# A change to a kernel

A Trainium2 kernel in raw Bass. Each change is traced through the code before it is run; then its result is given, and at the end why.

## The inputs

From the reference program:

~~~python
D_MODEL = 1024
BATCH = 1
SEQ = 512
DEPTH = 2
N_META = 16
BLOCK_Q = 128
MIX_WIDTH = D_MODEL // 2
V_HEAD_DIM = 64
MLA_HEADS = MIX_WIDTH // V_HEAD_DIM
QK_NOPE_DIM = 64
QK_ROPE_DIM = 32
QK_HEAD_DIM = QK_NOPE_DIM + QK_ROPE_DIM
Q_LORA_RANK = 3 * D_MODEL // 8
KV_LORA_RANK = D_MODEL // 4
ROPE_BASE = 10000.0
CONV_WIDTH = MIX_WIDTH
CONV_K = 3
S5_WIDTH = MIX_WIDTH
S5_GROUP = 16
S5_GROUPS = S5_WIDTH // S5_GROUP
S5_STATE = 64
N_BRANCH = 3
D_FF = 128 * ((8 * D_MODEL // 3 + 127) // 128)
ALPHA = (2.0 * DEPTH) ** 0.25
BETA = (8.0 * DEPTH) ** -0.25
LN_EPS = 1e-5
RMS_EPS = 1e-6
IN_SPLITS = (Q_LORA_RANK, KV_LORA_RANK, QK_ROPE_DIM, CONV_WIDTH, CONV_WIDTH, CONV_WIDTH, S5_WIDTH, N_BRANCH * D_MODEL)
D_IN = sum(IN_SPLITS)
kernel_name = "hybrid_mla_shortconv_s5_deepnorm_macaron"
~~~

The reference program's inputs, by name, type and shape:

~~~text
x: float32 [1, 512, 1024]
meta: float32 [16, 1024]
ffn1_w_gate: float32 [2, 1024, 2816]
ffn1_w_up: float32 [2, 1024, 2816]
ffn1_w_down: float32 [2, 2816, 1024]
ln1_g: float32 [2, 1024]
ln1_b: float32 [2, 1024]
w_in: float32 [2, 1024, 5792]
mla_q_norm_g: float32 [2, 384]
mla_w_uq: float32 [2, 384, 768]
mla_kv_norm_g: float32 [2, 256]
mla_w_ukv: float32 [2, 256, 1024]
mla_w_o: float32 [2, 512, 1024]
conv_w: float32 [2, 3, 512]
conv_b: float32 [2, 512]
conv_w_out: float32 [2, 512, 1024]
s5_a_re: float32 [2, 32, 64]
s5_a_im: float32 [2, 32, 64]
s5_log_dt: float32 [2, 32]
s5_b_re: float32 [2, 32, 64, 16]
s5_b_im: float32 [2, 32, 64, 16]
s5_c_re: float32 [2, 32, 16, 64]
s5_c_im: float32 [2, 32, 16, 64]
s5_d: float32 [2, 32, 16]
s5_w_glu: float32 [2, 512, 512]
s5_b_glu: float32 [2, 512]
s5_w_out: float32 [2, 512, 1024]
w_o: float32 [2, 1024, 1024]
ln2_g: float32 [2, 1024]
ln2_b: float32 [2, 1024]
ffn2_w_gate: float32 [2, 1024, 2816]
ffn2_w_up: float32 [2, 1024, 2816]
ffn2_w_down: float32 [2, 2816, 1024]
ln3_g: float32 [2, 1024]
ln3_b: float32 [2, 1024]
~~~

## The kernel

This version passes the check below. Parts that the changes do not touch are left out, as marked.

~~~python
import numpy as np
import concourse.bass as bass
from concourse import mybir
from contextlib import ExitStack
P = 128
D_MODEL, SEQ, DEPTH, N_META = 1024, 512, 2, 16
L = SEQ + N_META
HALF = L // 2
TB = 3
TOK = HALF // TB
SUM_AT = 272
MIX = D_MODEL // 2
HEADS, NOPE, ROPE, VDIM = 8, 64, 32, 64
# ... lines 14 to 20 left out
KD, NF, MT = D_MODEL // P, D_FF // P, MIX // P
TC = 8
# ... lines 23 to 25 left out
QT = [(i * P, min(P, L - i * P)) for i in range((L + P - 1) // P)]
NQ = len(QT)
# ... lines 28 to 36 left out
SLOTS = 4
RAW = 2
STATES_AT = 8
AHEAD = SLOTS - 1
PARTS = [(0, 6), (6, 8), (14, 8)]
PART_AT = [sum(2 * nf + KD for _, nf in PARTS[:n]) for n in range(len(PARTS))]
FFN_CH = 2 * NF + len(PARTS) * KD
WHOLE = KD // 2
# ... lines 45 to 50 stand in the diff
B_CONV = B_M1 + N_M1
B_V = B_CONV + 3 * MT
B_GLU = B_V + 2
B_HEAD = B_GLU + MT
B_MERGE = B_HEAD + 4 * HEADS
B_WO = B_MERGE + 4 * KD
B_FFN2 = B_WO + KD
CH = B_FFN2 + FFN_CH
# ... lines 59 to 80 left out
        self.eng, self.sem, self.base, self.per_layer = eng, sem, layer * per_layer, per_layer
# ... lines 82 to 99 left out
def build(nc, t):
# ... lines 101 to 104 left out
    with ctx:
        UNIT = L * 4
        base = (nc.sbuf_base + 31) // 32 * 32
        ctx.enter_context(nc.sbuf_tensor("arena", [P, ARENA_WORDS], f32))
# ... lines 109 to 118 left out
        xh, _ = new("x_hi", [P, KD, L], f32r)
# ... lines 120 to 126 left out
        U = lambda k: m0 + k * UNIT
        stat, stat_off = new("stat", [P, 5, L])
        ident, _ = new("ident", [P, P])
        ones, _ = new("ones", [P, P])
# ... lines 131 to 143 left out
        tok_tmp, _ = new("token_tmp", [P, 2, TB])
# ... lines 145 to 174 left out
        yh = at("s5_y_hi", [P, MT, L], f32r, U(41))
        yl = at("s5_y_lo", [P, MT, L], f32r, U(45))
# ... lines 177 to 182 left out
        slf = at("s5_rest", [P, MT, L], f32, U(28))
        ol = at("att_lo", [P, MT, L], f32r, U(32))
        olf = at("att_rest", [P, MT, L], f32, U(32))
        V = at("v", [P, NQ, HEADS * VDIM], f32, U(36))
        PT = at("probs_T", [P, NQ, L], f32, U(41))
# ... lines 188 to 190 left out
        vb = at("v_head", [P, 2, NQ, VDIM], f32, stat_off + 3 * UNIT)
# ... lines 192 to 196 left out
        ps = ctx.enter_context(nc.psum_tensor("ps", [P, 8, 512], f32))
        pair = lambda k: ps[:, 2 * k:2 * k + 2, 0:HALF]
        two = lambda ap: ap.rearrange("p (h t) -> p h t", h=2)
        HALVES = [slice(0, HALF), slice(HALF, L)]
        def sem(name):
            return ctx.enter_context(nc.semaphore(name))
        w_loaded = [sem(f"w_loaded{s}") for s in range(RAW)]
        w_rounded, w_split, chunk_done = sem("w_rounded"), sem("w_split"), sem("chunk_done")
        const_in, out_written = sem("const_in"), sem("out_written")
        x_ready = [sem("x_ready_a"), sem("x_ready_b")]
# ... lines 207 to 213 stand in the diff
        z_taken, ln_sums, ln_stat = sem("z_taken"), sem("ln_sums"), sem("ln_stat")
        ln_square = sem("ln_square")
# ... lines 216 to 226 left out
            sem("lat_ready"))
        k_zero, k_ready, k_taken, y_ready, y_taken, gelu_done, yh_done, y_split = (
# ... lines 229 to 235 stand in the diff
        s_split, o_split = sem("s_split"), sem("o_split")
        s_done, nb_ready, p_exp, p_ready, t_done, pt_done, pv_done, o_done = (
            sem("s_done"), sem("nb_ready"), sem("p_exp"), sem("p_ready"), sem("t_done"), sem("pt_done"),
# ... lines 239 to 245 stand in the diff
            eng.sem_inc(passed, 1)
        def loop(eng, start, end):
            eng.sem_inc(passed, 1)
            return eng.Fori(start, end)
        def takes_at(l, which, part):
            return l * TAKES + (0, FFN_TAKES, FFN_TAKES + WHOLE)[which] + part * KD
        def done_at(l, c):
            return l * CH + (c + 1 + SLOTS)
        @block.sync
        def _(sp):
            def load(l, c, it_chunks, ncols, src, k):
                wait_apart(sp, w_split, l * CH + it_chunks + (c + 1))
                dst = w_raw[:, c % RAW, 0:ncols].rearrange("p (k m) -> p k m", k=k)
                sp.dma_start(dst, src).then_inc(w_loaded[c % RAW], 16)
            def rows(w, l, r0, nk, c0, nm):
                return w[ds(l, 1), r0:r0 + nk * P, ds(c0, nm)].rearrange("a (k p) m -> p (a k) m", p=P)
            def load_q(l, c, it_chunks, h):
                wait_apart(sp, w_split, l * CH + it_chunks + (c + 1))
                dst = w_raw[:, c % RAW, 0:3 * P].rearrange("p (k m) -> p k m", k=3)
                uq, rot = t["mla_w_uq"], ROPE // 2
                sp.dma_start(dst[:, :, 0:QKD], rows(uq, l, 0, 3, h * QKD, QKD)).then_inc(w_loaded[c % RAW], 16)
# ... lines 267 to 269 left out
            def load_kr(l, c):
                wait_apart(sp, w_split, l * CH + (c + 1))
                dst = w_raw[:, c % RAW, 0:8 * P].rearrange("p (k m) -> p k m", k=KD)
                w_in, rot, at_ = t["w_in"], ROPE // 2, KR_AT + ROPE
                sp.dma_start(dst[:, :, 0:at_], rows(w_in, l, 0, KD, C_KR - KR_AT, at_)).then_inc(w_loaded[c % RAW], 16)
# ... lines 275 to 277 left out
            def ffn(l, b0, wg, wu, wd):
                for (f0, nf), at_ in zip(PARTS, PART_AT):
                    bu, bd = b0 + at_, b0 + at_ + 2 * nf
                    with sp.Fori(0, nf // 2) as i:
                        for j in range(2):
                            for n, w in enumerate((wg, wu)):
                                load(l, bu + 2 * j + n, i * 4, 8 * P, rows(w, l, 0, KD, (i * 2 + (f0 + j)) * P, P), KD)
# ... lines 285 to 291 stand in the diff
                for n, c0 in enumerate([C_U + P * k for k in range(MT)] + [P * k for k in range(5)]):
                    load(l, B_M1 + n, 0, 8 * P, rows(w_in, l, 0, KD, c0, P), KD)
# ... lines 294 to 297 left out
                w_v = t["mla_w_ukv"].rearrange("l r (h s d) -> l r h s d", h=HEADS, s=2)
# ... lines 299 to 323 left out
            for h, t0 in enumerate((N_META, HALF)):
                t1 = (h + 1) * HALF
                for k in range(KD):
                    sp.wait_ge(ln_out[h], (DEPTH - 1 if h == 0 else 3 * DEPTH - 1) * KD + k + 1)
                    sp.dma_start(t["out"][k * P:(k + 1) * P, t0 - N_META:t1 - N_META], z[:, k, t0:t1]).then_inc(out_written, 16)
            sp.wait_ge(out_written, 32 * KD)
        @block.gpsimd
        def _(pool):
# ... lines 332 to 357 left out
            pool.sem_inc(w_split, RAW)
# ... lines 359 to 375 left out
        def _(pe):
            pe.sem_inc(chunk_done, SLOTS)
            pe.sem_inc(t_done, 2)
# ... lines 379 to 382 left out
            def product(out, c, k0, hi, lo, n_tiles, first, last, m=P, at=0, split=None, halves=(0, 1), behind_first=None):
                s = c % SLOTS
                for n, (w, x) in enumerate(((w_hi, hi), (w_hi, lo), (w_lo, hi))):
# ... lines 386 to 389 left out
                    for k in range(n_tiles):
                        cols = slice((at + k) * m, (at + k + 1) * m)
                        for h in halves:
                            ins = nc.tensor.matmul(out[0:m, h], w[:, s, cols], x[:, k0 + k, HALVES[h]],
                                                   start=first and k == 0 and n == 0,
                                                   stop=last and k == n_tiles - 1 and n == 2)
                return ins
            def by_tiles(l, outs, c, hi, lo, ready, n0, nk=KD, halves=(0, 1), free=(), at_tile=None, then=None):
                for k in range(nk):
                    if k == at_tile:
                        then()
# ... lines 401 to 407 stand in the diff
                        for n, (w, x) in enumerate(((w_hi, hi), (w_hi, lo), (w_lo, hi))):
                            if k == 0 and n == 2:
                                split_ready(l, c + j)
                            for h in halves:
                                ins = nc.tensor.matmul(out[:, h], w[:, (c + j) % SLOTS, k * P:(k + 1) * P],
                                                       x[:, k, HALVES[h]],
                                                       start=k == 0 and n == 0, stop=k == nk - 1 and n == 2)
                        if k == nk - 1 and 1 in halves:
                            ins.then_inc(chunk_done, 1)
            def first_products(l, c, x0, n):
                by_tiles(l, [pair(0), pair(1)], c, xh, xl, x_ready[0], x0, halves=(0,),
                         free=[(z_half[1], n * 4 + (7 + j)) for j in range(2)], at_tile=KD - 2,
# ... lines 420 to 427 left out
                for j in (2, 3):
                    product(pair(j), c + j, 0, xh, xl, KD, True, True, halves=(1,)).then_inc(chunk_done, 1)
# ... lines 430 to 433 left out
            def layer_norm_first(l, which):
                n = l * 3 + which
                pe.wait_ge(ln_sums, n * 3 + 2)
                sum_over_features(stat[:, 1], pair(2)).then_inc(ln_stat, 1)
# ... lines 438 to 458 left out
            def last_tiles(l, which, c, hi, lo, nk):
                n = l * 3 + which
                t0 = takes_at(l, which, (len(PARTS) - 1) * (which != 1))
                for h in range(2):
                    for d in range(WHOLE, KD):
# ... lines 464 to 479 left out
                        ins.then_inc(half_done if h == 0 else chunk_done, 1)
# ... lines 481 to 484 left out
            def ffn(l, b0, w):
                x0 = l * 24 + w * 16
                for part, ((f0, nf), at_) in enumerate(zip(PARTS, PART_AT)):
                    bu, bd = b0 + at_, b0 + at_ + 2 * nf
                    n0 = (l * 2 + w) * NF + f0
                    t0 = takes_at(l, 2 * w, part)
                    if part == 0:
                        pe.wait_ge(silu_done, n0 + 2)
                        pe.wait_ge(hid_done, n0 + 2)
# ... lines 494 to 496 left out
                    with loop(pe, 1 if part == 0 else 0, nf // 2) as i:
                        for j in range(2):
                            c = bu + 2 * j
                            rounded(l, c, i * 4)
                            pe.wait_ge(silu_done, n0 + i * 2 + (j + 1))
                            product(pair(2 * j), c, 0, xh, xl, KD, True, True, split=(l, c, i * 4)).then_inc(chunk_done, 1)
                            rounded(l, c + 1, i * 4)
                            pe.wait_ge(z_taken, t0 + 2)
                            pe.wait_ge(hid_done, n0 + i * 2 + (j + 1))
                            product(pair(2 * j + 1), c + 1, 0, xh, xl, KD, True, True, split=(l, c + 1, i * 4)).then_inc(chunk_done, 1)
                    pe.wait_ge(silu_done, n0 + (nf + 1))
                    def down(d, at_loop, hid):
                        c = bd + d
                        pe.wait_ge(z_taken, t0 + at_loop + (d + 1))
                        if hid:
                            split_ready(l, c, at_loop)
                            pe.wait_ge(hid_done, n0 + (nf + 1))
# ... lines 514 to 516 left out
                        else:
                            rounded(l, c, at_loop)
                            product(pair(d % 2), c, 0, gh, gl, nf, True, True, split=(l, c, at_loop)).then_inc(chunk_done, 1)
# ... lines 520 to 527 left out
                    else:
                        pe.wait_ge(silu_done, n0 + (nf + 2))
# ... lines 530 to 544 left out
            def m1(l):
                pe.wait_ge(m1_taken, l * (N_M1 - 1) + SLOTS)
                first_products(l, B_M1, l * 24 + 8, l * 3)
                for n in range(SLOTS, N_M1):
# ... lines 549 to 555 left out
                    product(pair(n % 4), c, 0, xh, xl, KD, True, True, split=(l, c)).then_inc(chunk_done, 1)
# ... lines 557 to 569 left out
            def latent_sums(l):
                for n in range(2):
                    pe.wait_ge(rms_sums, l * 2 + (n + 1))
                    pe.wait_ge(f_taken, l * MT + (3 + n))
                    sum_over_features(stat[:, 3 + n], pair(2 + n)).then_inc(rms_stat, 1)
            def conv(l):
                for n in range(3 * MT):
# ... lines 577 to 588 left out
                    product(pair(CONV_PAIR[n]), c, 0, xh, xl, KD, True, True, split=(l, c)).then_inc(chunk_done, 1)
# ... lines 590 to 602 left out
            def s5_outputs(l):
# ... lines 604 to 606 left out
                for m in range(MT):
# ... lines 608 to 610 left out
                    for j in range(TC):
                        for bank, (lo, up) in enumerate(((0, 4), (4, 8))):
# ... lines 613 to 615 left out
                            nc.tensor.matmul(ps[:, a + bank, (s0 - lo) * NC:4 * NC], K[:, m, j, :],
                                             ug[:, s0 - j:up - j, m, :], start=j == 0, stop=False,
                                             skip_group_check=True)
                    for s in range(TC):
                        for ri in range(2):
                            for q in range(4):
                                p = 4 * m + q
                                ins = nc.tensor.matmul(
                                    ps[32 * q:32 * q + 32, a + s // 4, (s % 4) * NC:(s % 4 + 1) * NC],
                                    cl[:, s, ri, p * 32:(p + 1) * 32], X[:, ri, p, :],
# ... lines 626 to 633 stand in the diff
                pe.wait_ge(conv_taken, l * 3 * MT + 3 * MT)
                for k in range(2):
                    c = B_V + k
                    s = c % SLOTS
                    split_ready(l, c)
# ... lines 639 to 647 stand in the diff
                    split_ready(l, c, i * 8)
                    pe.wait_ge(conv_sig, l * HEADS + i * 2 + b)
                    product(pair(3 - b), c, 0, cqh, cql, 3, True, True).then_inc(chunk_done, 1)
                def make_k(i, b):
                    c = B_HEAD + 4 * b + 1
                    split_ready(l, c, i * 8)
                    pe.wait_ge(conv_mul, l * HEADS + i * 2 + b)
                    product(pair(2 + b), c, 0, kvh3, kvl3, 2, True, True).then_inc(chunk_done, 1)
# ... lines 656 to 660 left out
                def branch(i, b, part):
                    c = B_HEAD + 4 * b + 3
                    if part == 0:
                        split_ready(l, c, i * 8)
                        pe.wait_ge(o_done, l * HEADS + i * 2 + b)
                    return product(pair(3 - b), c, 2 * part, zh, zl, 2, part == 0, part == 1, at=2 * part)
                def scores(h0, b, j):
                    q0, nq = QT[j]
                    if j == 0:
                        pe.wait_ge(q_ready, h0 + (b + 1))
                        pe.wait_ge(k_copied, h0 + (b + 1))
                    if j < NQ - 1:
                        ins = nc.tensor.matmul(ps[:, j % 2, 0:q0 + P], qT[0:QKD, b, q0:q0 + nq],
                                               kT[0:QKD, b, 0:q0 + P], start=True, stop=True)
                    else:
                        for h in range(2):
                            ins = nc.tensor.matmul(ps[0:nq, h, 0:HALF], qT[0:QKD, b, q0:q0 + nq],
                                                   kT[0:QKD, b, h * HALF:(h + 1) * HALF], start=True, stop=True)
                    ins.then_inc(s_done, 1)
                def transposes(h0, b, j):
                    q0, nq = QT[j]
                    buf = (NQ * b + j) % 2
                    wait_apart(pe, p_ready, (h0 + b) * NQ + (j + 1))
                    wait_apart(pe, pt_done, (h0 + b) * NQ + (j + 1))
                    for k in range(j + 1):
                        k0, nk = QT[k]
                        if nk == P:
                            ins = nc.tensor.transpose(ps[:, 2 + buf, k * nq:(k + 1) * nq],
                                                      pr[0:nq, buf, k0:k0 + P], ident[0:nq, 0:nq])
                        else:
                            ins = nc.tensor.matmul(ps[0:nk, 2 + buf, k * nq:(k + 1) * nq],
# ... lines 692 to 715 stand in the diff
                    transposes(h0, b, 0)
                    scores(h0, b, 2)
                    transposes(h0, b, 1)
                    scores(h0, b, 3)
                    gate(i, b, 1).then_inc(chunk_done, 1)
                    transposes(h0, b, 2)
                    branch(i, b, 0)
# ... lines 723 to 740 stand in the diff
                with loop(pe, 0, HEADS // 2 - 1) as i:
                    head(i, 0, i)
                    head(i, 1, i + 1)
# ... lines 744 to 751 stand in the diff
                            n = 2 * b + r
# ... lines 753 to 758 stand in the diff
                            if b == 0:
                                pe.wait_ge((s_split, o_split)[r], l * MT + MT)
                            product(pair(2 * (n % 2) + 1), c + 1, 0, yhi, ylo, MT, True, True, split=(l, c + 1, i * 8)).then_inc(chunk_done, 1)
            def w_o(l):
                pe.wait_ge(merge_mul, l * 2 * KD + (2 * KD + 1))
                by_tiles(l, [pair(0), pair(1)], B_WO, mh, ml, mix_done, l * KD)
                layer_norm_first(l, 1)
                for d in range(2, WHOLE):
                    c = B_WO + d
                    rounded(l, c)
                    pe.wait_ge(z_taken, takes_at(l, 1, 0) + (d + 1))
# ... lines 770 to 775 stand in the diff
                conv(l)
                s5_outputs(l)
# ... lines 778 to 787 left out
        def _(act):
            def ACTV(out, in_, f=ACT.Copy, **kw):
                return nc.scalar.activation(out, in_, f, **kw)
            def round_ahead(l, c, per4=0, i=None, times=1):
                c += AHEAD
                if isinstance(i, int):
                    c, i = c + i * per4 * SLOTS, None
                n = max(COLS[c % CH], COLS[(c + (times - 1) * per4 * SLOTS) % CH])
                v, free = l * (CH // RAW) + (c // RAW + 1), l * CH + (c + 1)
                if i is not None:
                    v, free = v + i * (per4 * SLOTS // RAW), free + i * (per4 * SLOTS)
                act.wait_ge(chunk_done, free)
                act.wait_ge(w_loaded[c % RAW], v * 16)
                ACTV(w_hi[:, c % SLOTS, 0:n], w_raw[:, c % RAW, 0:n]).then_inc(w_rounded, 1)
# ... lines 802 to 814 left out
            def norm_tile(l, which, k, h):
# ... lines 816 to 822 left out
                ACTV(z[:, k, HALVES[1]], z[:, k, HALVES[1]], ACT.Identity, bias=par[:, col:col + 1]).then_inc(ln_out[1], 1)
                act.wait_ge(ln_out[1], n * KD + (k + 1))
                ACTV(xh[:, k, HALVES[1]], z[:, k, HALVES[1]]).then_inc(ln_hi, 1)
# ... lines 826 to 852 left out
            def ffn(l, b0, w):
                def gate(part, i, j, ahead=True):
# ... lines 855 to 858 left out
                    if isinstance(i, int):
                        act.wait_ge(chunk_done, done_at(l, c + 4 * i))
                        dst = glf[:, 2 * i + j]
                    else:
                        act.wait_ge(chunk_done, done_at(l, c) + i * 4)
                        dst = glf[:, ds(i * 2 + j, 1)].rearrange("p a t -> p (a t)")
                    ACTV(two(dst), pair(2 * j), ACT.Silu).then_inc(silu_done, 1)
                    round_ahead(l, c + 1, 1, i, nf // 2)
                gate(0, 0, 0, ahead=False)
                if w == 0:
                    act.wait_ge(s5p_in, l * 16 + 16)
                    ACTV(s5p[:, 2], s5p[:, 2], ACT.Exp).then_inc(dt_done, 1)
                gate(0, 0, 1)
                if w == 0:
# ... lines 873 to 875 left out
                    ACTV(s5p[:, 7], s5p[:, 4], ACT.Sin, scale=0.5).then_inc(trig_done, 1)
# ... lines 877 to 892 left out
            def take_turned(l, n):
                act.wait_ge(lf_turned, l * 8 + (n + 1))
                ACTV(lfT[:, n % 2, 4 * (n // 2):4 * (n // 2) + 4],
                     ps[:, 4 + n % 4, :].rearrange("p (q n) -> p q n", q=4)).then_inc(lf_taken, 1)
            def take_toeplitz(l):
                wait_apart(act, k_zero, l + 1)
                for m in range(MT):
                    act.wait_ge(k_ready, l * MT + (m + 1))
                    for q in range(4):
                        r = slice(32 * q, 32 * q + 32)
                        ACTV(K[r, m, :, r], ps[r, 2 + m, 0:TC * 32].rearrange("p (j o) -> p j o", j=TC)).then_inc(k_taken, 1)
            act.sem_inc(silu_done, 2)
# ... lines 905 to 916 stand in the diff
                act.wait_ge(x_ready[1], l * 24 + 8)
                act.dma_start(par[:], t["par"][ds(l, 1)].rearrange("a p c -> (a p) c")).then_inc(par_in, 16)
# ... lines 919 to 922 left out
                for n in range(N_M1):
# ... lines 924 to 936 left out
                    act.wait_ge(chunk_done, done_at(l, c))
# ... lines 938 to 943 left out
                    elif n < MT + 3:
                        ACTV(two(cqf[:, n - MT]), src).then_inc(m1_taken, 1)
                    else:
                        ACTV(two(kvf[:, n - MT - 3]), src).then_inc(m1_taken, 1)
                act.wait_ge(rms_taken, l + 1)
                ACTV(stat[:, 3:5], stat[:, 3:5], ACT.Sqrt).then_inc(rms_sd, 1)
# ... lines 950 to 953 left out
                for m in range(MT):
                    act.wait_ge(y_taken, l * MT + (m + 1))
                    ACTV(ug[:, :, m], ug[:, :, m], ACT.Gelu_apprx_tanh).then_inc(gelu_done, 1)
                act.wait_ge(kr_done, l + 1)
                for b in range(2):
                    ins = ACTV(kT[64:96, b], kr[64:96])
# ... lines 960 to 978 stand in the diff
                    ACTV(two(qT[0:NOPE, b]), pair(3 - b)[0:NOPE]).then_inc(q_copied, 1)
                def take_k(i, b):
                    c = B_HEAD + 4 * b + 1
                    act.wait_ge(chunk_done, done_at(l, c) + i * 8)
                    ACTV(two(kT[0:NOPE, b]), pair(2 + b)[0:NOPE]).then_inc(k_copied, 1)
                def take_v(i, b):
                    ACTV(vb[:, b], V[:, :, ds((i * 2 + b) * VDIM, VDIM)]).then_inc(vb_done, 1)
                def take_gate(i, b):
                    act.wait_ge(chunk_done, done_at(l, B_HEAD + 4 * b + 2) + i * 8)
                    act.wait_ge(conv_mul, l * HEADS + i * 2 + b)
                    ACTV(two(stat[:, 0]), pair(2 + b), ACT.Tanh, scale=0.5).then_inc(conv_sig, 1)
                def exps(i, b, j):
                    n, buf = (l * HEADS + i * 2 + b) * NQ + (j + 1), (NQ * b + j) % 2
                    q0, nq = QT[j]
# ... lines 993 to 999 left out
                def copy_t(i, b, j):
                    n, bank = (l * HEADS + i * 2 + b) * NQ + (j + 3), 2 + (NQ * b + j) % 2
                    q0, nq = QT[j]
# ... lines 1003 to 1009 left out
                    ins.then_inc(pt_done, 1)
                def take_o(i, b):
                    wait_apart(act, pv_done, l * HEADS + i * 2 + (b + 1))
                    ACTV(olf[64 * b:64 * b + 64, ds(i, 1)].rearrange("p a (h t) -> p (a h) t", h=2),
                         pair(2 + b)[64 * b:64 * b + 64]).then_inc(o_done, 1)
                def head(i, b, i_next, swapped=None):
# ... lines 1016 to 1031 left out
                    if i_next is not None:
                        take_k(i_next, 1 - b)
                        take_v(i_next, 1 - b)
                        round_ahead(l, B_HEAD + 4 * (1 - b), 2, i_next)
                        if swapped is not None:
                            act.wait_ge(w_swapped, swapped)
                        round_ahead(l, B_HEAD + 4 * (1 - b) + 1, 2, i_next)
                    take_o(i, b)
                round_ahead(l, B_HEAD)
                take_q(0, 0)
# ... lines 1042 to 1047 stand in the diff
                    head(i, 0, i, l * SWAPPED + (i * 2 + 4) * 32)
                    head(i, 1, i + 1, l * SWAPPED + (i * 2 + 5) * 32)
                head(HEADS // 2 - 1, 0, HEADS // 2 - 1)
                head(HEADS // 2 - 1, 1, None)
                with act.Fori(0, KD // 2) as i:
                    for n in range(4):
                        c = B_MERGE + 2 * n
                        round_ahead(l, c, 2, i, KD // 2)
                        act.wait_ge(chunk_done, done_at(l, c) + i * 8)
                        act.wait_ge(merge_mul, l * 2 * KD + i * 4 + (n + 1))
                        ACTV(two(stat[:, n % 2]), pair(2 * (n % 2)), ACT.Tanh, scale=0.5).then_inc(gate_sig, 1)
# ... lines 1059 to 1062 left out
        def _(dve):
            tt, ts, stt = nc.vector.tensor_tensor, nc.vector.tensor_scalar, nc.vector.scalar_tensor_tensor
# ... lines 1065 to 1071 left out
            def layer_norm(l, which, st, scale, bd):
                n = l * 3 + which
                t0 = takes_at(l, which, (len(PARTS) - 1) * (which != 1))
                def take(k):
                    dve.wait_ge(chunk_done, done_at(l, bd + k))
# ... lines 1077 to 1083 left out
                def take_half(k, h):
                    if h == 0:
                        dve.wait_ge(half_done, n * 4 + (k - 3))
                    else:
                        dve.wait_ge(chunk_done, done_at(l, bd + k))
# ... lines 1089 to 1122 left out
                def tail(h):
# ... lines 1124 to 1133 left out
                    ts(v_, v_, LN_EPS / ALPHA ** 2, None, ADD).then_inc(ln_var, 1)
# ... lines 1135 to 1166 left out
            def layer_norm_shift():
                tt(stat[:, 1], z[:, 0], z[:, 1], ADD).then_inc(ln_sums, 1)
            def ffn(l, b0, w, st):
                for part, ((f0, nf), at_) in enumerate(zip(PARTS, PART_AT)):
                    bu, bd = b0 + at_, b0 + at_ + 2 * nf
                    t0 = takes_at(l, 2 * w, part)
                    for f in range(nf):
                        n0 = (l * 2 + w) * NF + f0 + f
                        dve.wait_ge(silu_done, n0 + 3)
                        dve.wait_ge(chunk_done, done_at(l, bu + 2 * f + 1))
# ... lines 1177 to 1181 left out
                        if w == 1 and part == 0:
                            for k in ((f,), (f, f + 2))[f >= 4]:
                                tt(z[:, k, HALVES[0]], xhf[:, k, HALVES[0]], xlf[:, k, HALVES[0]], ADD)
                        if part == len(PARTS) - 1 and f == nf - 2:
                            layer_norm_shift()
                    if part == len(PARTS) - 1:
                        break
                    for d in range(KD):
                        dve.wait_ge(chunk_done, done_at(l, bd + d))
                        ins = stt(two(z[:, d]), pair(d % 2), 0.5 / ALPHA, two(z[:, d]), MUL, ADD)
# ... lines 1192 to 1197 stand in the diff
                    (s5_angles, s5_turn, s5_coefficients)[f](l, st)
                if part == 0 and f >= 3:
                    in_step(l, f - 3, st)
                if part == 1:
                    if f < 5:
# ... lines 1203 to 1215 stand in the diff
                dve.wait_ge(dt_done, l + 1)
                tt(q(3), q(2), q(0), MUL)
                st.done(tt(q(4), q(2), q(1), MUL))
                st.done(ts(q(5), q(4), TWO_PI_INV, ROUND, MUL, ADD))
                st.done(ts(q(5), q(5), ROUND, None, SUB))
                for c in (PI_A, PI_B, PI_C):
                    st.done(stt(q(4), q(5), -c, q(4), MUL, ADD))
                ts(q(4), q(4), SIN_MAX, -SIN_MAX, ALU.min, ALU.max).then_inc(trig_in, 1)
# ... lines 1224 to 1276 left out
            def in_step(l, j, st):
# ... lines 1278 to 1284 left out
                if j == TC - 1:
                    dve.sem_inc(lf_ready, 1)
# ... lines 1287 to 1299 left out
                     wi[:, :, 1:1 + w], w)
            def out_step(l, j, st):
# ... lines 1302 to 1308 stand in the diff
                p4 = [tmp[:, k] for k in range(4)]
                for dst, a, b in zip(p4, (lr, li, lr, li), (br, bi, bi, br)):
                    ins = tt(by_pair(dst), a, b, MUL)
                st.done(ins)
                tt(cl[:, j, 0], p4[0], p4[1], ADD)
                st.done(tt(cl[:, j, 1], p4[2], p4[3], SUB))
                if j == TC - 1:
                    dve.sem_inc(cl_ready, 1)
            def conv_tile(l, m, st):
                n0 = 3 * m
                def there(n):
                    dve.wait_ge(chunk_done, done_at(l, B_CONV + n0 + n))
# ... lines 1321 to 1370 left out
            def latent_sums(l, st):
# ... lines 1372 to 1382 left out
                dve.wait_ge(chunk_done, done_at(l, B_M1 + N_M1 - 1))
# ... lines 1384 to 1386 left out
                tt(kr[64:96], kr[64:96], stat[64:96, 2], ADD).then_inc(kr_done, 1)
            def latent_stats(l):
                dve.wait_ge(rms_stat, l * 2 + 2)
                for n, width in enumerate((QR, KVR)):
                    ins = ts(two(stat[:, 3 + n]), pair(2 + n), 1.0 / width, RMS_EPS, MUL, ADD)
                ins.then_inc(rms_taken, 1)
# ... lines 1393 to 1406 left out
            def s5_outputs(l, st):
                for m in range(MT):
                    dve.wait_ge(y_ready, l * MT + (m + 1))
                    half = lambda ap: ap.rearrange("p (h s) c -> p h s c", h=2)
                    stt(half(ug[:, :, m]), half(ug[:, :, m]), par[:, PC_D + m:PC_D + m + 1],
                        ps[:, 2 * (m % 2):2 * (m % 2) + 2, 0:HALF].rearrange("p h (s c) -> p h s c", s=TC // 2),
                        MUL, ADD).then_inc(y_taken, 1)
                tok = lambda ap: ap.rearrange("p (c s) -> p c s", s=TC)
                for m in range(MT):
                    dve.wait_ge(gelu_done, l * MT + (m + 1))
                    gelu = ug[:, :, m].rearrange("p s c -> p c s")
                    st.done(ts(tok(yh[:, m]), gelu, 1.0, None, MUL))
                    tt(tok(yl[:, m]), gelu, tok(yhf[:, m]), SUB).then_inc(y_split, 1)
# ... lines 1420 to 1426 stand in the diff
                def rope_q(i, b):
                    dve.wait_ge(chunk_done, done_at(l, B_HEAD + 4 * b) + i * 8)
                    src = pair(3 - b)
                    tt(two(qT[64:96, b]), src[64:96], two(rope_cos[64:96]), MUL)
                    follow(tt(two(stat[64:96, 1 + b]), src[96:128], two(rope_sin[96:128]), MUL),
                           q_turned, at_head(i, b) + 1)
                    tt(qT[64:96, b], qT[64:96, b], stat[64:96, 1 + b], ADD).then_inc(q_ready, 1)
                def row_max(i, b, j):
                    q0, nq = QT[j]
                    col = NQ * b + j
                    dve.wait_ge(s_done, at_head(i, b) * NQ + (j + 1))
# ... lines 1438 to 1445 left out
                def normalise(i, b, j):
                    q0, nq = QT[j]
                    col, buf = NQ * b + j, (NQ * b + j) % 2
                    dve.wait_ge(p_exp, at_head(i, b) * NQ + (j + 1))
# ... lines 1450 to 1453 left out
                def take_branch(i, b):
                    dve.wait_ge(conv_sig, at_head(i, b) + 1)
                    dve.wait_ge(chunk_done, done_at(l, B_HEAD + 4 * b + 3) + i * 8)
                    dst = mlf[:, ds(i * 2 + b, 1)].rearrange("p a (h t) -> p (a h) t", h=2)
                    stt(dst, two(stat[:, 0]), 1.0, pair(3 - b), ADD, MUL).then_inc(conv_mul, 1)
                def head(i, b, i_next, last=False):
# ... lines 1460 to 1467 left out
                    row_max(i, b, 4)
                    take_branch(i, b)
                    normalise(i, b, 4)
                    if not last:
                        rope_q(i_next, 1 - b)
                rope_q(0, 0)
                with loop(dve, 0, HEADS // 2 - 1) as i:
                    st.enter(i, 30)
                    head(i, 0, i)
                    head(i, 1, i + 1)
                    st.leave(HEADS // 2 - 1)
                head(HEADS // 2 - 1, 0, HEADS // 2 - 1)
                head(HEADS // 2 - 1, 1, 0, last=True)
            def split_branches(l, st):
                for m in range(MT):
                    st.done(ts(sh[:, m], slf[:, m], 1.0, None, MUL))
                    tt(sl[:, m], slf[:, m], shf[:, m], SUB).then_inc(s_split, 1)
                dve.wait_ge(o_done, l * HEADS + HEADS)
# ... lines 1486 to 1488 left out
            def merge(l, st):
                with loop(dve, 0, KD // 2) as i:
                    st.enter(i, 6)
                    for b in range(2):
                        k = ds(i * 2 + b, 1)
                        flat = lambda ap: ap[:, k].rearrange("p a t -> p (a t)")
                        for r in range(2):
                            n = 2 * b + r
                            dve.wait_ge(gate_sig, l * 2 * KD + i * 4 + (n + 3))
                            dve.wait_ge(chunk_done, done_at(l, B_MERGE + 2 * n + 1) + i * 8)
# ... lines 1499 to 1505 left out
            dve.sem_inc(hid_done, 2)
            dve.sem_inc(z_taken, 2)
            dve.sem_inc(z_half[1], 4)
            dve.sem_inc(merge_mul, 2)
            dve.memset(minus_half[:], -0.5)
            for v in (tok_mean, tok_root):
# ... lines 1512 to 1522 stand in the diff
                st = Steps(dve, dve_step, l, DVE_STEPS)
# ... lines 1524 to 1531 stand in the diff
                conv_tile(l, 0, st)
                scan_turned_back(l, 2, st)
# ... lines 1534 to 1551 left out
def _layout(inp):
    a = {n: np.ascontiguousarray(inp[n]) for n in _WEIGHTS}
    a["x_T"] = np.ascontiguousarray(np.concatenate([inp["meta"], inp["x"][0]], 0).T)
    tiles = lambda v: v.reshape(DEPTH, -1, P).transpose(0, 2, 1)
# ... lines 1556 to 1598 left out
~~~

## The check

Each version is built for the chip and then run in the instruction-level simulator with its race detector on. The run must end, and the outputs must be finite and agree with the reference within bounds. A version can fail by a data race, a semaphore race, a deadlock, NaN or inf, wrong values, a read of memory that it has not written, or a refusal by the build. The simulator fills memory that was never written with NaN and refuses most reads of bytes that still belong to an earlier tile.

## Change 1, to the kernel above

~~~diff
--- before.py
+++ after.py
@@ -45,6 +45,8 @@
 FFN_TAKES = (len(PARTS) - 1) * KD + WHOLE
 TAKES = 2 * FFN_TAKES + WHOLE
 HALF_BANK = [(0, 2, 1, 3), (0, 2, 0, 2)]
+V_BANK = [6, 7, 4, 5, 0]
+WARM = 30
 B_FFN1 = 0
 B_M1 = B_FFN1 + FFN_CH
 N_M1 = 10
@@ -207,7 +209,8 @@
         z_half = [sem("z_half_a"), sem("z_half_b")]
         half_done, ln_dev, ln_root = sem("half_done"), sem("ln_dev"), sem("ln_root")
         ln_out = [sem("ln_out_a"), sem("ln_out_b")]
-        tile_in = [sem(f"tile_in{k}") for k in range(KD)]
+        pair_in = [sem(f"pair_in{k}") for k in range(KD // 2)]
+        rest_in = [sem(f"rest_in{k}") for k in range(2)]
         par_in, s5p_in, b_in, c_in = sem("par_in"), sem("s5p_in"), sem("b_in"), sem("c_in")
         dve_step, passed = sem("dve_step"), sem("passed")
         silu_done, hid_done = sem("silu_done"), sem("hid_done")
@@ -229,7 +232,7 @@
             sem("k_zero"), sem("k_ready"), sem("k_taken"), sem("y_ready"), sem("y_taken"), sem("gelu_done"),
             sem("yh_done"), sem("y_split"))
         glu_sig, glu_out = sem("glu_sig"), sem("glu_out")
-        kr_done, kr_set, v_taken = sem("kr_done"), sem("kr_set"), sem("v_taken")
+        kr_done, kr_set, v_done, v_taken = sem("kr_done"), sem("kr_set"), sem("v_done"), sem("v_taken")
         q_copied, k_copied, q_turned, q_ready, vb_done = (sem("q_copied"), sem("k_copied"), sem("q_turned"),
                                                           sem("q_ready"), sem("vb_done"))
         w_swapped, conv_sig, conv_mul = sem("w_swapped"), sem("conv_sig"), sem("conv_mul")
@@ -239,7 +242,7 @@
             sem("pv_done"), sem("o_done"))
         gate_sig, merge_mul, mix_rest, mix_hi_done, mix_done = (sem("gate_sig"), sem("merge_mul"), sem("mix_rest_done"),
                                                                 sem("mix_hi_done"), sem("mix_done"))
-        ones_set, first_hi = sem("ones_set"), sem("first_hi")
+        ones_set, first_hi, table_set = sem("ones_set"), sem("first_hi"), sem("table_set")
         block = ctx.enter_context(nc.Block())
         def wait_apart(eng, s, value):
             eng.wait_ge(s, value)
@@ -285,7 +288,6 @@
                     with sp.Fori(0, KD // 2) as i:
                         for d in range(2):
                             load(l, bd + d, i * 2, nf * P, rows(wd, l, f0 * P, nf, (i * 2 + d) * P, P), nf)
-            sp.dma_start(z[:, 0], t["x_T"][0:P, :]).then_inc(tile_in[0], 16)
             with sp.Fori(0, DEPTH) as l:
                 ffn(l, B_FFN1, t["ffn1_w_gate"], t["ffn1_w_up"], t["ffn1_w_down"])
                 w_in = t["w_in"]
@@ -401,7 +403,7 @@
                     for j, out in enumerate(outs):
                         if k == 0:
                             rounded(l, c + j)
-                            if j < len(free):
+                            if j < len(free) and free[j]:
                                 pe.wait_ge(*free[j])
                         if j == 0:
                             pe.wait_ge(ready, n0 + (k + 1))
@@ -626,8 +628,8 @@
                                     start=False, stop=ri == 1, skip_group_check=True)
                     ins.then_inc(y_ready, 1)
             def glu(l):
-                pe.wait_ge(v_taken, l * NQ + NQ)
-                by_tiles(l, [pair(m) for m in range(MT)], B_GLU, yh, yl, y_split, l * MT, nk=MT)
+                by_tiles(l, [pair(MT - 1 - m) for m in range(MT)], B_GLU, yh, yl, y_split, l * MT, nk=MT,
+                         free=[(v_taken, l * NQ + 2), (v_taken, l * NQ + 4), None, (v_taken, l * NQ + NQ)])
             def values(l):
                 pe.wait_ge(lat_ready, l * 5 + 5)
                 pe.wait_ge(y_taken, l * MT + MT - 1)
@@ -639,9 +641,14 @@
                     for i in range(NQ):
                         tok = slice(k * L + i * P, k * L + (i + 1) * P)
                         for n, (x, w) in enumerate(((kvh, w_hi), (kvl, w_hi), (kvh, w_lo))):
-                            ins = nc.tensor.matmul(ps[:, (4 + i) % 8, :], x[:, tok], w[:, s, 0:HEADS * VDIM],
+                            ins = nc.tensor.matmul(ps[:, V_BANK[i], :], x[:, tok], w[:, s, 0:HEADS * VDIM],
                                                    start=k == 0 and n == 0, stop=k == 1 and n == 2)
-                    ins.then_inc(chunk_done, 1)
+                        if k == 1:
+                            ins.then_inc(v_done, 1)
+                    if k == 0:
+                        ins.then_inc(chunk_done, 1)
+                pe.wait_ge(v_done, l * NQ + NQ)
+                pe.sem_inc(chunk_done, 1)
             def heads(l):
                 def make_q(i, b):
                     c = B_HEAD + 4 * b
@@ -692,24 +699,24 @@
                                                    pr[0:nq, buf, k0:k0 + nk], ident[0:nq, 0:nq],
                                                    start=True, stop=True)
                     ins.then_inc(t_done, 1)
-                def values_sum(h0, b, last):
-                    wait_apart(pe, pt_done, (h0 + b) * NQ + (NQ + 2))
+                def values_ready(h0, b, tiles, last):
+                    wait_apart(pe, pt_done, (h0 + b) * NQ + (tiles + 2))
                     wait_apart(pe, vb_done, h0 + (b + 1))
                     if last:
                         pe.wait_ge(conv_sig, h0 + (b + 1))
                     else:
                         pe.wait_ge(q_copied, h0 + (b + 2))
                         pe.wait_ge(q_turned, h0 + (b + 2))
-                    for half in range(2):
-                        todo = [k for k in range(NQ) if QT[k][0] < (half + 1) * HALF]
-                        for k in todo:
-                            k0, nk = QT[k]
-                            q0 = max(k0, half * HALF)
-                            ins = nc.tensor.matmul(
-                                ps[64 * b:64 * b + 64, 4 + 2 * b + half, q0 - half * HALF:HALF],
-                                vb[0:nk, b, k, :], PT[0:nk, k, q0:(half + 1) * HALF],
-                                start=k == 0, stop=k == todo[-1], skip_group_check=True)
-                    ins.then_inc(pv_done, 1)
+                def values_sum(h0, b, half):
+                    todo = [k for k in range(NQ) if QT[k][0] < (half + 1) * HALF]
+                    for k in todo:
+                        k0, nk = QT[k]
+                        q0 = max(k0, half * HALF)
+                        ins = nc.tensor.matmul(
+                            ps[64 * b:64 * b + 64, 4 + 2 * b + half, q0 - half * HALF:HALF],
+                            vb[0:nk, b, k, :], PT[0:nk, k, q0:(half + 1) * HALF],
+                            start=k == 0, stop=k == todo[-1], skip_group_check=True)
+                    return ins
                 def head(i, b, i_next, last=False):
                     h0, n0, n = l * HEADS + i * 2, l * HEADS + i_next * 2, 1 - b
                     gate(i, b, 0)
@@ -723,18 +730,27 @@
                     transposes(h0, b, 3)
                     scores(h0, b, 4)
                     branch(i, b, 1).then_inc(chunk_done, 1)
-                    if not last:
-                        make_q(i_next, n)
+                    if last:
+                        values_ready(h0, b, 3, last)
+                        values_sum(h0, b, 0)
+                        transposes(h0, b, 4)
+                        values_ready(h0, b, NQ, last)
+                        values_sum(h0, b, 1).then_inc(pv_done, 1)
+                        return
+                    make_q(i_next, n)
                     transposes(h0, b, 4)
-                    if not last:
-                        make_k(i_next, n)
-                    values_sum(h0, b, last)
-                    if not last:
-                        scores(n0, n, 0)
-                        scores(n0, n, 1)
+                    make_k(i_next, n)
+                    values_ready(h0, b, NQ, last)
+                    for half in range(2):
+                        ins = values_sum(h0, b, half)
+                    ins.then_inc(pv_done, 1)
+                    scores(n0, n, 0)
+                    scores(n0, n, 1)
+                pe.wait_ge(glu_sig, l * MT + 1)
+                make_q(0, 0)
+                pe.wait_ge(glu_sig, l * MT + 2)
+                make_k(0, 0)
                 pe.wait_ge(glu_sig, l * MT + MT)
-                make_q(0, 0)
-                make_k(0, 0)
                 pe.wait_ge(kr_set, l + 1)
                 scores(l * HEADS, 0, 0)
                 scores(l * HEADS, 0, 1)
@@ -744,8 +760,6 @@
                 head(HEADS // 2 - 1, 0, HEADS // 2 - 1)
                 head(HEADS // 2 - 1, 1, 0, last=True)
             def merge(l):
-                pe.wait_ge(o_done, l * HEADS + HEADS)
-                pe.wait_ge(conv_mul, l * HEADS + HEADS)
                 with loop(pe, 0, KD // 2) as i:
                     for b in range(2):
                         for r, (yhi, ylo) in enumerate(((sh, sl), (oh, ol))):
@@ -753,6 +767,9 @@
                             c = B_MERGE + 2 * n
                             rounded(l, c, i * 8)
                             pe.wait_ge(gate_sig, l * 2 * KD + i * 4 + (n + 1))
+                            if n == 1:
+                                pe.wait_ge(o_done, l * HEADS + HEADS)
+                                pe.wait_ge(conv_mul, l * HEADS + HEADS)
                             product(pair(2 * (n % 2)), c, 0, xh, xl, KD, True, True, split=(l, c, i * 8)).then_inc(chunk_done, 1)
                             rounded(l, c + 1, i * 8)
                             pe.wait_ge(merge_mul, l * 2 * KD + i * 4 + (n + 1))
@@ -770,6 +787,8 @@
                     product(pair(d % 2), c, 0, mh, ml, KD, True, True, split=(l, c)).then_inc(chunk_done, 1)
                 last_tiles(l, 1, B_WO, mh, ml, KD)
             pe.wait_ge(ones_set, 1)
+            for n in range(WARM):
+                nc.tensor.matmul(ps[:, 7, 0:P], ones[:], ones[:], start=True, stop=True)
             with loop(pe, 0, DEPTH) as l:
                 ffn(l, B_FFN1, 0)
                 m1(l)
@@ -905,12 +924,20 @@
             act.sem_inc(gate_sig, 2)
             act.sem_inc(m1_taken, 4)
             act.sem_inc(pt_done, 2)
-            for k in range(1, KD):
-                act.dma_start(z[:, k], t["x_T"][k * P:(k + 1) * P, :]).then_inc(tile_in[k], 16)
+            x_in = t["x_T"].rearrange("(k p) t -> p k t", p=P)
+            for k in range(0, KD, 2):
+                act.dma_start(z[:, k:k + 2, HALVES[0]], x_in[:, k:k + 2, HALVES[0]]).then_inc(pair_in[k // 2], 16)
+            for n in range(2):
+                k = slice(n * KD // 2, (n + 1) * KD // 2)
+                act.dma_start(z[:, k, HALVES[1]], x_in[:, k, HALVES[1]]).then_inc(rest_in[n], 16)
+            act.wait_ge(ones_set, 1)
+            ACTV(tok_tmp[:, 0, 0:1], ones[:, 0:1], ACT.Silu).then_inc(table_set, 1)
+            for c in range(2):
+                round_ahead(0, c - AHEAD)
             for dst, name in ((ident[:], "c_ident"), (mask[:], "c_mask"), (rope_cos[64:96, :], "c_cos"),
                               (rope_sin[64:96, :], "c_sin"), (rope_sin[96:128, :], "c_sin")):
                 act.dma_start(dst, t[name]).then_inc(const_in, 16)
-            for c in range(SLOTS):
+            for c in range(2, SLOTS):
                 round_ahead(0, c - AHEAD)
             with act.Fori(0, DEPTH) as l:
                 act.wait_ge(ln_out[0], l * KD)
@@ -960,19 +987,16 @@
                 ins.then_inc(kr_set, 1)
                 for k in range(2):
                     round_ahead(l, B_V + k)
-                act.wait_ge(chunk_done, done_at(l, B_V + 1))
                 for k in range(NQ):
-                    ACTV(V[:, k], ps[:, (4 + k) % 8, :]).then_inc(v_taken, 1)
+                    act.wait_ge(v_done, l * NQ + (k + 1))
+                    ACTV(V[:, k], ps[:, V_BANK[k], :]).then_inc(v_taken, 1)
                 for m in range(MT):
                     if m == MT - AHEAD:
                         act.wait_ge(w_swapped, l * SWAPPED + 64)
                     round_ahead(l, B_GLU + m)
                     act.wait_ge(chunk_done, done_at(l, B_GLU + m))
-                    if m >= 2:
-                        act.wait_ge(glu_out, l * MT + (m - 1))
-                    ACTV(two(stat[:, 2 + m % 2]), pair(m), ACT.Sigmoid,
+                    ACTV(two(stat[:, m]), pair(MT - 1 - m), ACT.Sigmoid,
                          bias=par[:, PC_GB + m:PC_GB + m + 1]).then_inc(glu_sig, 1)
-                wait_apart(act, glu_out, l * MT + MT)
                 def take_q(i, b):
                     c = B_HEAD + 4 * b
                     act.wait_ge(chunk_done, done_at(l, c) + i * 8)
@@ -1042,6 +1066,7 @@
                 act.wait_ge(w_swapped, l * SWAPPED + 3 * 32)
                 round_ahead(l, B_HEAD + 1)
                 take_k(0, 0)
+                wait_apart(act, glu_out, l * MT + MT)
                 wait_apart(act, v_taken, l * NQ + NQ)
                 take_v(0, 0)
                 with act.Fori(0, HEADS // 2 - 1) as i:
@@ -1192,6 +1217,8 @@
                         follow(ins, z_taken, t0 + (d + 3))
                         if w == 0 and part == 0 and d < 6:
                             turn_step(l, d, st)
+                        if w == 0 and part == 1 and d in (1, 3, 5):
+                            out_step(l, (d + 1) // 2, st)
                 layer_norm(l, 2 * w, st, 0.5 / ALPHA, b0 + PART_AT[-1] + 2 * PARTS[-1][1])
             def tables_beside(l, part, f, st):
                 if part == 0 and f < 3:
@@ -1203,13 +1230,12 @@
                         in_step(l, f + 3, st)
                     elif f == 5:
                         turn_step(l, 6, st)
+                    elif f == 6:
                         turn_step(l, 7, st)
                         cmul(st, [bS[:, 0], bS[:, 1]], each(s5cf[:, 0], 32), each(s5cf[:, 1], 32), by_pair(bS[:, 0]),
                              by_pair(bS[:, 1]), 32)
-                    else:
-                        out_step(l, f - 5, st)
-                if part == 2 and f < 5:
-                    out_step(l, f + 3, st)
+                if part == 2 and f < 4:
+                    out_step(l, f + 4, st)
             s5_q = lambda k: s5p[:, k]
             def s5_angles(l, st):
                 q = s5_q
@@ -1302,7 +1328,7 @@
                 if j == 1:
                     dve.wait_ge(c_in, l * 16 + 16)
                     st.done(ts(cl[:, 0, 1], cl[:, 0, 1], -1.0, None, MUL))
-                if j == 3:
+                if j == 4:
                     dve.wait_ge(lf_turned, l * 8 + 8)
                 lr, li = (s5lam[:, n].unsqueeze(2).to_broadcast([P, PAIRS, 32]) for n in range(2))
                 br, bi = (by_pair(cl[:, j - 1, n]) for n in range(2))
@@ -1420,7 +1446,7 @@
                 for m in range(MT):
                     dve.wait_ge(glu_sig, l * MT + (m + 1))
                     gelu = ug[:, :, m].rearrange("p s c -> p c s")
-                    tt(tok(slf[:, m]), gelu, tok(stat[:, 2 + m % 2]), MUL).then_inc(glu_out, 1)
+                    tt(tok(slf[:, m]), gelu, tok(stat[:, m]), MUL).then_inc(glu_out, 1)
             def heads(l, st):
                 scale = QKD ** -0.5
                 at_head = lambda i, b: l * HEADS + i * 2 + b
@@ -1512,11 +1538,15 @@
                 dve.memset(v[:], 0.0)
             dve.memset(stat[:, 1:3, HALVES[1]], 0.0).then_inc(ln_sums, 1)
             dve.memset(ones[:], 1.0).then_inc(ones_set, 1)
-            for k in range(KD):
-                dve.wait_ge(tile_in[k], 16)
-                ts(xh[:, k], z[:, k], 1.0, None, MUL).then_inc(first_hi, 1)
-                dve.wait_ge(first_hi, k + 1)
-                for h in range(2):
+            dve.wait_ge(table_set, 1)
+            for h in range(2):
+                for k in range(KD):
+                    if h == 0 and k % 2 == 0:
+                        dve.wait_ge(pair_in[k // 2], 16)
+                    if h == 1 and k % 4 == 0:
+                        dve.wait_ge(rest_in[k // 4], 16)
+                    ts(xh[:, k, HALVES[h]], z[:, k, HALVES[h]], 1.0, None, MUL).then_inc(first_hi, 1)
+                    dve.wait_ge(first_hi, h * KD + k + 1)
                     tt(xl[:, k, HALVES[h]], z[:, k, HALVES[h]], xhf[:, k, HALVES[h]], SUB).then_inc(x_ready[h], 1)
             dve.wait_ge(const_in, 16 * 5)
             with loop(dve, 0, DEPTH) as l:
@@ -1524,8 +1554,8 @@
                 ffn(l, B_FFN1, 0, st)
                 scan_begin(l, st)
                 latent_sums(l, st)
+                latent_stats(l)
                 scan(l, st)
-                latent_stats(l)
                 st.done(dve.memset(conv_u[:, 0:2], 0.0))
                 scan_turned_back(l, 0, st)
                 scan_turned_back(l, 1, st)
~~~

### Trace

1. The diff, in order.
- Constants `V_BANK`, `WARM`.
- Semaphores: `tile_in` becomes `pair_in`/`rest_in`; `v_done` and `table_set` are new.
- The sync load of `z[:, 0]` goes; `by_tiles` accepts a None in `free`.
- `glu` uses pairs 3,2,1,0 with staged `v_taken` waits; `values` uses `V_BANK` and `v_done`.
- `values_sum` is split; the last head runs half 0 before `transposes(4)`.
- `make_q`/`make_k` wait `glu_sig` 1 and 2.
- `merge` moves its `o_done`/`conv_mul` waits to n == 1.
- 30 warm matmuls go to bank 7; ACT loads x in six DMAs and runs a Silu.
- Sigmoids write `stat[:, m]`; the `glu_out` wait moves.
- `out_step` calls shift, `lf_turned` moves from j == 3 to 4; the first rounding goes by halves; `latent_stats` precedes `scan`.

2. Start-up. DVE increments `ones_set` and then waits `table_set` 1. ACT issues its DMAs, waits `ones_set`, writes `tok_tmp[:, 0, 0:1]` from `ones` and increments `table_set`. There is no cycle. `tok_tmp` is later DVE scratch, and DVE has waited for ACT's write. `round_ahead(0, -3)` and `(0, -2)` give c = 0, 1: `chunk_done` 1 and 2 are met by the initial 4, and `w_loaded` 16 comes from sync loads allowed by `w_split` = 2. Nothing there needs `const_in`.

3. Does each x byte land before its read? Half 0 of tiles 2n, 2n+1 is under `pair_in[n]`, waited at k = 0,2,4,6. Half 1 of tiles 0-3 and 4-7 is under `rest_in`, waited at k = 0 and 4. Each semaphore gets one DMA, so 16 means landed. `first_hi` runs 1..16 and each SUB waits h*8+k+1. `x_ready[0]` and `x_ready[1]` each end at 8, as before. Removing the sync load leaves no unwritten tile.

4. Warm matmuls read `ones` after `ones_set` and write bank 7 with start and stop. PE is the bank's only user then, and the Trainium skill's TensorE page says matmuls start and complete in program order. Closed.

5. `values`. Tiles i = 0..4 go to banks 6,7,4,5,0, the same set as (4+i)%8. `conv_taken` full and `y_taken` 3 (bank 0 was last read for m = 2) precede. `v_done` rises 5 per layer, on the completing matmul of each bank. For k = 0 the matmul increments `chunk_done`; for k = 1 the sequencer does, after `v_done` reaches l*5+5, so completion is genuine and ordered. ACT reads bank `V_BANK[k]` at k+1 while PE writes a different bank.

6. `glu`. j = 0 takes banks 6,7 after `v_taken` 2 (tiles 0,1), j = 1 banks 4,5 after 4, j = 3 banks 0,1 after 5. For j = 2, None: what frees banks 2,3? `s5_outputs` m = 3 used them and DVE read them with `y_taken` 4. ACT waits `y_taken` 4 for its last gelu, before any V copy, so the `v_taken` 2 already waited implies it.

7. Sigmoid m reads `pair(3-m)`, the pair of chunk m, into `stat[:, m]`; DVE reads `stat[:, m]`. Four distinct rows replace two, so the dropped per-m `glu_out` wait has no overwrite left to guard. Do stat 0,1 still have earlier readers? The chunk needs all four `y_split`, which follow earlier DVE work. `vb` starts at stat 3, and the `glu_out` 4 wait stands before `take_v`. `take_gate` writes stat 0 after that. `take_q` and `take_k` now precede the wait: partitions 64-95 of `kT` were already written by the `kr` copies before the glu, so its space was likely free; the placement of `qT` is left out.

8. `make_q(0,0)` writes pair 3 after `glu_sig` 1, which read pair 3; `make_k` writes pair 2 after `glu_sig` 2, which read pair 2. Scores in banks 0,1 keep the wait for 4. ACT's remaining sigmoids need from PE only GLU chunks, already issued, so no cycle forms.

9. Last head, b = 1. Half 0 covers columns 0..263 and k tiles 0,1,2 (starts 0,128,256). `pt_done` base+5 with initial 2 means three copies: query tiles 0,1,2, columns up to 383. Enough. Later copies write columns from 384, disjoint. It writes bank 6; transposes use 2,3 and `branch` uses 4,5, scores 0,1. Could `conv_sig` hang before `transposes(4)`? DVE's `take_branch` waits the same `conv_sig` before `normalise(4)`, which `transposes(4)` needs; so ACT's gate already came earlier than that. No new cycle. `values_ready(NQ)` precedes half 1.

10. `merge` n = 0 writes banks 0,1, whose last scores were consumed before `p_ready` of tile 4, waited by `transposes(4)`; then banks 2,3, whose copies are covered by `pt_done` base+7. Pairs 2 and 3 come at n = 1, behind `o_done` and `conv_mul`. ACT's Tanh into stat 0 comes after `take_o`, whose `pv_done` follows `normalise(4)`, behind `take_branch` on DVE, a strict FIFO by the skill's TensorE page. So the old read of stat 0 is behind it.

11. `out_step`: j = 1,2,3 after d = 1,3,5 in part 1, j = 4..7 at part 2 f = 0..3; each runs once and in order, behind `turn_step` 7. Is `lf_turned` needed by j = 3? The wait stays at part 2 f = 0, so it cannot deadlock anew, but `cl[:, 3]` is written before it. The `lf` and `cl` placements are left out. Sizes: `cl` is 8*2*512 words, 32 KiB; `lfT` takes 8 turns of 512 words, 16 KiB, the size of `cl[:, 4:8]`. A wait at j = 4 fits an overlay with the turns' input, `lfS`, of the same size; the printed lines show no overlap with slot 3.

12. `latent_stats` before `scan` waits `rms_stat` 2; PE's sums wait `rms_sums` and `f_taken` 4. If `scan` incremented `f_taken` this would hang; its increment is left out, and `scan_begin` stands earlier. `stat[:, 3:5]` held the sums across `scan` before, so `scan` does not use it. Nothing printed shows a cycle.

13. Weighing: the visible moves in PSUM, stat and start-up are each ordered. The riskiest new access is the unguarded `cl[:, 3]` write, then `f_taken`; neither is shown to fail. For PSUM, the riskiest is pair 1 in `glu`, closed by ACT's `y_taken` wait ahead of `v_taken`. The forecast is a pass, with residual risk of a race in left-out overlays.

Verdict before the run: it passes the check (chance of passing: 75 in 100).

### Result

The version failed with a data race.

~~~text
RaceCondition: Single-core race (core 0)
WRITE(stat_55) without proper synchronization with prior op READ(stat_55) which is DVE instruction #544, but this WRITE is only synchronized with DVE instructions through #542.
Prior Instruction I-13916 : DVE TensorTensor wait:S[glu_sig]>=R[DVE_tmp_13542] out=[dt.float32@s5_rest_106_set+528:[[2112, 128], [1, 528]]] in=[dt.float32@s5_u_83_set+66:[[2112, 128], [1, 66], [264, 8]], dt.float32@stat_55_set+528:[[2640, 128], [1, 528]]] op=AluOpType.mult  update:S[glu_out]++1
Current Instruction I-13925 : DVE TensorTensor out=[dt.float32@stat_55_set+169488:[[2640, 32], [1, 528]]] in=[dt.float32@ps_set+396288:[[4096, 32], [512, 2], [1, 264]], dt.float32@rope_sin_60_set+50688:[[528, 32], [1, 528]]] op=AluOpType.mult  update:S[q_turned]++1
  Fi
~~~

## Trying a fix

The message says that the current instruction, I-13925, writes `stat` row 1, partitions 64-95 (169488 = 64*2640 + 528), while row 1 may still be read by I-13906's successor in the report, prior instruction I-13916, DVE #544. I-13916 is the GLU product for m = 1. I-13925 is the second product of `rope_q(0, 0)`, into `stat[64:96, 1 + b]`. DVE is known complete only through #542. Before, the GLU used rows 2 and 3. The change to `tok(stat[:, m])` brought row 1 in, while `make_q(0, 0)` now needs only `glu_sig` 1 and ACT's `glu_out` wait follows `take_q`. Queue order alone does not finish the read. DVE must wait for its own `glu_out` before `rope_q(0, 0)`; a wait elsewhere would delay the early products. Row 2 in `rope_q(0, 1)` and row 0 in `take_gate` come behind ACT's full `glu_out` wait. The message is cut after "Fi".

~~~diff
--- before.py
+++ after.py
@@ -1497,4 +1497,5 @@
                     if not last:
                         rope_q(i_next, 1 - b)
+                dve.wait_ge(glu_out, l * MT + MT)
                 rope_q(0, 0)
                 with loop(dve, 0, HEADS // 2 - 1) as i:
~~~

The count l*MT+MT completes all four GLU products before the rope writes row 1. They stand earlier in the DVE queue and need only sigmoids that do not wait for heads, so no cycle forms. `take_q` still writes `qT` early; the first rope product wrote `qT` without a report against the GLU reads, which makes an overlay with them unlikely. Remaining risks are a later fault in the split last head, in `merge`, or in the second layer. Chance of passing: 80 in 100.

The patched version passed the check.

The run confirms that the wait closes the reported pair and that no further fault shows; the patched version was not run on a chip. The cure waits for all four products, though by the printed rows `l * MT + 2` would cover row 1 (not run). The try's "a wait elsewhere would delay the early products" is too wide: a DVE wait between the two rope products would also stand before the write of row 1 and would not hold back `make_q` or `make_k` on PE. The placement of `qT` is left out, so its early write rests on the passing run and not on the printed lines. The cause's "I-13906's successor in the report" is false: the message names I-13916 itself as the prior instruction.

## Why change 1 failed

For this pair the check's message sets the rule: a later DVE write to bytes that an earlier DVE instruction reads needs a completion that the writer has waited for, itself or through another engine, or an explicit drain between them; place in the queue is not enough. ACT's count `glu_sig` proves nothing about DVE's multiplies. In the passing kernel the sigmoids used only rows 2 and 3, so the first rope's row 1 was not touched here.

On a chip, harm is unlikely (not run). The multiplies for m = 2 and m = 3 and the first rope multiply stand between the pair, and the Trainium skill's TensorE page calls the VectorE queue strict FIFO. Its VectorE page measures stale reads only for adjacent read-after-write, removed by one intervening op. It does not treat write-after-read.

The trace in hindsight. Step 7 failed. It said "Four distinct rows replace two, so the dropped per-m `glu_out` wait has no overwrite left to guard". It checked rows 0 and 3 against `take_gate` and `vb`, and earlier readers of rows 0 and 1, but never the next writer of rows 1 and 2.

That writer is printed in `rope_q`, and `rope_q(0, 0)` is the first call in DVE's `heads`. Step 8 saw `make_q` released at `glu_sig` 1, yet followed only the PSUM pairs and not DVE's consumer of that chunk. The only `glu_out` wait left in the printed lines was ACT's, after `take_k(0, 0)`, on no path to the first `rope_q`.

Step 13's claim that the visible moves in stat are each ordered falls with step 7. Step 10's reuse of stat 0 in `merge` is a different case: there ACT waits, through `pv_done`, on a DVE instruction queued behind the read. The patched version keeps those lines and nothing was reported there. The recounted `pt_done`, `V_BANK` and `cl` figures hold.

To carry over. When a change moves a scratch result to other rows, find the next writer of each newly used row, same engine included, and name the completion wait between that row's last read and the write. Here the checker did not accept DVE program order alone.
